# One transformer layer with stick-breaking and dilated attention and gated convolutional FFN

A Trainium2 kernel in Tile, and a series of changes to it. Each change is traced through the code, then its result is given.

The kernel runs one layer over 256 tokens of width 2048 by walking a single list `chunks` of weight pieces: value, query/key, output, up and down projections. For each chunk `ahead` issues loads into five `raw` slots on the sync queue, up to two chunks ahead. One chunk ahead, ScalarE and VectorE split the pieces into `wh` and `wl`, and TensorE accumulates the products in PSUM banks of `ps_mm`. Each attention head is a Python generator that `step()` advances by one segment after every chunk, so head work is interleaved with the projections. RMS norms are applied as scale factors on projection results, for example through `rB`, `rstd1` and `r2B`. Tile derives waits from the order in which the code writes and reads each tile, and frees a slot when the last accessor of its tile is done.

## The inputs

The reference program's inputs, by name, type and shape:

~~~text
x: float32 [1, 256, 2048]
pre_mix_gain: float32 [1, 2048]
post_mix_gain: float32 [1, 2048]
pre_ffn_gain: float32 [1, 2048]
post_ffn_gain: float32 [1, 2048]
w_in: float32 [1, 2048, 6144]
sb_out_gain: float32 [1, 1024]
dil_out_gain: float32 [1, 1024]
w_out: float32 [1, 2048, 2048]
w_up: float32 [1, 2048, 11008]
conv_w: float32 [1, 3, 11008]
conv_b: float32 [1, 11008]
w_down: float32 [1, 5504, 2048]
~~~

## The kernel

This version passes the check below.

~~~python
from contextlib import ExitStack
import numpy as np
import concourse.bass as bass
import concourse.tile as tile
from concourse import mybir
from concourse._compat import with_exitstack
F32 = mybir.dt.float32
F32R = mybir.dt.float32r
BF16 = mybir.dt.bfloat16
AF = mybir.ActivationFunctionType
ALU = mybir.AluOpType
PSUM = bass.MemoryType.PSUM
P = 128
D = 2048
S = 256
KT = D // P
NH = 16
DFF = 5504
FT = DFF // P
EPS = 1e-6
RAW_BUFS = 5
SCALE = 128.0 ** -0.5
NEG = -1e30
C_ID, C_TRI, C_LNC, C_COS, C_SIN, C_MSK, C_END = 0, 128, 256, 640, 896, 1152, 1280
P_PRE, P_HEAD, P_FFN, P_CW, P_CB, P_END = 0, 16, 32, 48, 48 + 258, 48 + 258 + 86
@with_exitstack
def layer_kernel(ctx: ExitStack, tc: tile.TileContext, a, out: bass.AP):
    nc = tc.nc
    V, A, T, G = nc.vector, nc.scalar, nc.tensor, nc.gpsimd
    cpool = ctx.enter_context(tc.tile_pool(name="cpool", bufs=1))
    wpool = ctx.enter_context(tc.tile_pool(name="wpool", bufs=3))
    small = ctx.enter_context(tc.tile_pool(name="small", bufs=4))
    ps_mm = ctx.enter_context(tc.tile_pool(name="ps_mm", bufs=4, space=PSUM))
    ps_at = ctx.enter_context(tc.tile_pool(name="ps_at", bufs=4, space=PSUM))
    HALF = 1024
    def load(src, w):
        raws = []
        for lo in range(0, w, HALF):
            n = min(HALF, w - lo)
            raw = wpool.tile([P, n], F32, tag="raw", name="raw", bufs=RAW_BUFS, padded_shape=[P, HALF])
            nc.sync.dma_start(raw, src[:, lo:lo + n])
            raws.append(raw)
        return raws
    def split(raws):
        parts = []
        for raw in raws:
            n = raw.shape[1]
            wh = wpool.tile([P, n], F32R, tag="wh", name="wh", bufs=4, padded_shape=[P, HALF])
            wl = wpool.tile([P, n], F32R, tag="wl", name="wl", bufs=4, padded_shape=[P, HALF])
            A.copy(wh, raw)
            V.tensor_tensor(wl, raw, wh.bitcast(F32), op=ALU.subtract)
            parts.append((wh, wl))
        return parts
    def mm_stationary(ps, parts, hi, lo):
        for i, (wh, wl) in enumerate(parts):
            for j in range(8):
                k = 8 * i + j
                ws = wh[:, j * P:(j + 1) * P]
                T.matmul(ps, ws, hi[:, k, :], start=(k == 0), stop=False)
                T.matmul(ps, ws, lo[:, k, :], start=False, stop=False)
            for j in range(8):
                k = 8 * i + j
                T.matmul(ps, wl[:, j * P:(j + 1) * P], hi[:, k, :], start=False, stop=(k == KT - 1))
    def mm_moving(ps, parts, hi, lo, k0, first, last):
        for i, (wh, wl) in enumerate(parts):
            n = wh.shape[1] // 512
            for t in range(2):
                ts = slice(t * P, (t + 1) * P)
                for j in range(n):
                    k = k0 + 2 * i + j
                    ws = wh[:, j * 512:(j + 1) * 512]
                    T.matmul(ps[t], hi[:, k, ts], ws, start=(first and i == 0 and j == 0), stop=False)
                    T.matmul(ps[t], lo[:, k, ts], ws, start=False, stop=False)
                for j in range(n):
                    k = k0 + 2 * i + j
                    T.matmul(ps[t], hi[:, k, ts], wl[:, j * 512:(j + 1) * 512], start=False,
                             stop=(last and i == len(parts) - 1 and j == n - 1))
    def rstd_of(v, n):
        l = small.tile([P, n], F32, tag=f"rl{n}", name="rl")
        A.activation(l, v, AF.Ln)
        r0 = small.tile([P, n], F32, tag=f"r0{n}", name="r0")
        A.activation(r0, l, AF.Exp, scale=-0.5)
        q = small.tile([P, n], F32, tag=f"rq{n}", name="rq")
        V.tensor_tensor(q, r0, r0, op=ALU.mult)
        V.tensor_tensor(q, q, v, op=ALU.mult)
        V.tensor_scalar(q, q, -0.5, 1.5, op0=ALU.mult, op1=ALU.add)
        r = small.tile([P, n], F32, tag=f"rr{n}", name="rr")
        V.tensor_tensor(r, r0, q, op=ALU.mult)
        return r
    chunks = []
    for g in range(4):
        for kq in range(4):
            chunks.append(("v", g, kq, a["w_v"][g, kq], 2048))
        for h in range(4 * g, 4 * g + 4):
            for s in range(2):
                chunks.append(("qk", h, s, a["w_qk"][h, s], 2048))
    for c0, c1 in ((0, 1), (2, 3)):
        for c, kqs in ((c0, (0, 1, 2)), (c1, (0, 1, 2)), (c0, (3,)), (c1, (3,))) if c0 == 0 else ((2, (0, 1, 2, 3)), (3, (0, 1, 2, 3))):
            for kq in kqs:
                chunks.append(("out", c, kq, a["w_o"][c, kq], 2048))
    for j in range(FT):
        for s in range(2):
            chunks.append(("up", j, s, a["w_up"][j, s], 2048))
    NDK = (FT + 3) // 4
    for c in range(4):
        for kq in range(NDK):
            n = min(4, FT - 4 * kq)
            chunks.append(("down", c, kq, a["w_dn"][c, :, kq * 2048:kq * 2048 + n * 512], n * 512))
    raws, parts_of = {}, {}
    LOADS, SPLITS = 2, 1
    def ahead(i):
        while len(raws) < min(len(chunks), i + 1 + LOADS):
            j = len(raws)
            raws[j] = load(chunks[j][3], chunks[j][4])
        while len(parts_of) < min(len(chunks), i + 1 + SPLITS):
            j = len(parts_of)
            parts_of[j] = split(raws[j])
        return parts_of[i]
    par = cpool.tile([P, P_END], F32, name="par")
    A.dma_start(par, a["par"])
    cst = cpool.tile([P, C_END], F32, name="cst")
    x1 = cpool.tile([P, 2, D], F32, name="x1")
    hT = [cpool.tile([P, KT, S], F32R, tag=f"hT{i}", name=f"hT{i}") for i in range(2)]
    ident = cst[:, C_ID:C_ID + P]
    phA = tc.tile_pool(name="phA", bufs=2)
    apool = phA.__enter__()
    mix = [apool.tile([P, NH, S], F32R, name=f"mix{i}", bufs=1) for i in range(2)]
    mg = apool.tile([P, 2, D], F32, name="mg", bufs=1)
    gbc = apool.tile([P, D], F32, name="gbc", bufs=1)
    raws[0] = None
    for p4 in range(4):
        xt = wpool.tile([P, 4, S], F32, tag="raw", name="xt", bufs=RAW_BUFS)
        nc.sync.dma_start(xt, a["xT"][:, p4 * 4 * S:(p4 + 1) * 4 * S].rearrange("p (k s) -> p k s", k=4))
        if p4 == 0:
            raws[0] = load(chunks[0][3], chunks[0][4])
        for j in range(4):
            k = 4 * p4 + j
            gp = par[:, P_PRE + k:P_PRE + k + 1]
            A.activation(hT[0][:, k, :], xt[:, j, :], AF.Copy, scale=gp)
            V.scalar_tensor_tensor(hT[1][:, k, :], xt[:, j, :], gp, hT[0][:, k, :].bitcast(F32), op0=ALU.mult, op1=ALU.subtract)
    A.dma_start(cst, a["cst"])
    A.dma_start(x1, a["x"].rearrange("(t p) d -> p t d", p=P))
    negones = cpool.tile([P, P], F32, name="negones")
    G.memset(negones, -1.0)
    ones = cpool.tile([P, P], F32, name="ones")
    G.memset(ones, 1.0)
    idb = cpool.tile([P, P], BF16, name="idb")
    mskb = cpool.tile([P, P], BF16, name="mskb")
    G.tensor_copy(idb, ident)
    G.tensor_copy(mskb, cst[:, C_MSK:C_MSK + P])
    ss = small.tile([P, 2], F32, tag="ssx", name="ssx", bufs=1)
    for t in range(2):
        A.activation(mg[:, t, :], x1[:, t, :], AF.Square, accum_out=ss[:, t:t + 1])
    v0 = small.tile([P, 2], F32, tag="vx", name="vx", bufs=1)
    V.tensor_scalar(v0, ss, 1.0 / D, EPS, op0=ALU.mult, op1=ALU.add)
    r0_ = rstd_of(v0, 2)
    rstd1 = cpool.tile([P, 2], F32, name="rstd1")
    V.tensor_copy(rstd1, r0_)
    def along_rows(r, name):
        ps = ps_at.tile([P, S], F32, tag="at", name=name)
        for t in range(2):
            dg = small.tile([P, P], F32, tag="diag", name="diag", bufs=1)
            V.tensor_scalar(dg, ident, r[:, t:t + 1], None, op0=ALU.mult)
            T.matmul(ps[:, t * P:(t + 1) * P], ones, dg, start=True, stop=True)
        return ps
    rB = apool.tile([P, 2, S], F32, name="rB", bufs=1)
    rps = along_rows(rstd1, "rps")
    V.tensor_scalar(rB[:, 0, :], rps, SCALE, None, op0=ALU.mult)
    V.tensor_copy(rB[:, 1, :], rps)
    cosR = apool.tile([P, 2, S], F32, name="cosR", bufs=1)
    sinR = apool.tile([P, 2, S], F32, name="sinR", bufs=1)
    for s in range(2):
        V.tensor_tensor(cosR[:, s, :], cst[:, C_COS:C_COS + S], rB[:, s, :], op=ALU.mult)
        V.tensor_tensor(sinR[:, s, :], cst[:, C_SIN:C_SIN + S], rB[:, s, :], op=ALU.mult)
    vts = {}
    def finish_head(h, at, den):
        vt = vts[h // 4]
        hc = slice((h % 4) * P, (h % 4 + 1) * P)
        po = ps_at.tile([P, 2, P], F32, tag="at", name="po")
        T.matmul(po[:, 0, :], at[:, 0:P], vt[:, 0, hc], start=True, stop=True)
        T.matmul(po[:, 1, :], at[:, P:2 * P], vt[:, 0, hc], start=True, stop=False)
        T.matmul(po[:, 1, :], at[:, 2 * P:3 * P], vt[:, 1, hc], start=False, stop=True)
        hs = small.tile([P, 2], F32, tag="hs", name="hs")
        for t in range(2):
            jk = apool.tile([P, P], F32, tag="jk", name="jk")
            A.activation(jk, po[:, t, :], AF.Square, accum_out=hs[:, t:t + 1])
        v = small.tile([P, 2], F32, tag="hv", name="hv")
        if den is None:
            V.tensor_scalar(v, hs, 1.0 / P, EPS, op0=ALU.mult, op1=ALU.add)
        else:
            e2 = small.tile([P, 2], F32, tag="e2", name="e2")
            V.scalar_tensor_tensor(e2, den, EPS, den, op0=ALU.mult, op1=ALU.mult)
            V.scalar_tensor_tensor(v, hs, 1.0 / P, e2, op0=ALU.mult, op1=ALU.add)
        r = rstd_of(v, 2)
        on = apool.tile([P, 2, P], F32, tag="on", name="on")
        for t in range(2):
            V.tensor_scalar(on[:, t, :], po[:, t, :], r[:, t:t + 1], None, op0=ALU.mult)
        yield
        pt = ps_at.tile([P, S], F32, tag="at", name="pt")
        for t in range(2):
            T.transpose(pt[:, t * P:(t + 1) * P], on[:, t, :], ident)
        gp = par[:, P_HEAD + h:P_HEAD + h + 1]
        A.activation(mix[0][:, h, :], pt, AF.Copy, scale=gp)
        V.scalar_tensor_tensor(mix[1][:, h, :], pt, gp, mix[0][:, h, :].bitcast(F32), op0=ALU.mult, op1=ALU.subtract)
    def stick_head(h, ps):
        qk = apool.tile([P, 2, S], F32, tag="qk", name="qk", bufs=3)
        V.tensor_tensor(qk, ps, rB, op=ALU.mult)
        yield
        z = ps_at.tile([P, 3 * P], F32, tag="at", name="z")
        T.matmul(z[:, 0:S], qk[:, 1, 0:P], qk[:, 0, :], start=True, stop=False, skip_group_check=True)
        T.matmul(z[:, S:3 * P], qk[:, 1, P:S], qk[:, 0, P:S], start=False, stop=False, skip_group_check=True)
        T.matmul(z[:, 0:P], idb, mskb, start=False, stop=False, skip_group_check=True)
        T.matmul(z[:, S:3 * P], idb, mskb, start=False, stop=True, skip_group_check=True)
        e = apool.tile([P, 3 * P], F32, tag="t15", name="e", bufs=3)
        A.activation(e, z, AF.Abs)
        A.activation(e, e, AF.Exp, scale=-1.0)
        A.activation(e, e, AF.Ln, bias=1.0)
        sp = apool.tile([P, 3 * P], F32, tag="t15", name="sp", bufs=3)
        V.scalar_tensor_tensor(sp, z, 0.0, e, op0=ALU.max, op1=ALU.add)
        yield
        T.matmul(z, cst[:, C_TRI:C_TRI + P], sp, start=False, stop=False, skip_group_check=True)
        T.matmul(z[:, P:S], negones, sp[:, S:3 * P], start=False, stop=True, skip_group_check=True)
        at = apool.tile([P, 3 * P], F32, tag="atw", name="atw", bufs=3)
        A.activation(at, z, AF.Exp)
        yield
        yield from finish_head(h, at, None)
    def dilated_head(h, ps):
        rot = apool.tile([P, 2, S], F32, tag="t2", name="rot", bufs=3)
        A.copy(rot[0:64], ps[64:128])
        A.copy(rot[64:128], ps[0:64])
        qk = apool.tile([P, 2, S], F32, tag="qk", name="qk", bufs=3)
        V.tensor_tensor(qk, ps, cosR, op=ALU.mult)
        V.tensor_tensor(rot, rot, sinR, op=ALU.mult)
        V.tensor_tensor(qk, qk, rot, op=ALU.add)
        yield
        z = ps_at.tile([P, 3 * P], F32, tag="at", name="z")
        T.matmul(z[:, 0:P], qk[:, 0, 0:P], qk[:, 1, 0:P], start=True, stop=True)
        T.matmul(z[:, P:3 * P], qk[:, 0, P:S], qk[:, 1, :], start=True, stop=True)
        sm = apool.tile([P, 3 * P], F32, tag="t15", name="sm", bufs=3)
        m = small.tile([P, 2], F32, tag="m", name="m")
        den = small.tile([P, 2], F32, tag="den", name="den")
        for t, cs in ((0, slice(0, P)), (1, slice(P, 3 * P))):
            V.tensor_tensor_reduce(sm[:, cs], z[:, cs], cst[:, C_LNC + cs.start:C_LNC + cs.stop], scale=1.0, scalar=NEG,
                                   op0=ALU.add, op1=ALU.max, accum_out=m[:, t:t + 1])
        V.tensor_scalar(m, m, -1.0, None, op0=ALU.mult)
        for t, cs in ((0, slice(0, P)), (1, slice(P, 3 * P))):
            A.activation(sm[:, cs], sm[:, cs], AF.Exp, bias=m[:, t:t + 1], accum_out=den[:, t:t + 1])
        yield
        pt = ps_at.tile([P, 3 * P], F32, tag="at", name="ptw")
        for i in range(3):
            T.transpose(pt[:, i * P:(i + 1) * P], sm[:, i * P:(i + 1) * P], ident)
        at = apool.tile([P, 3 * P], F32, tag="atw", name="atw", bufs=3)
        A.copy(at, pt)
        yield
        yield from finish_head(h, at, den)
    class Rows:
        def __init__(self, dst, name):
            self.dst = dst
            self.ss = small.tile([P, 2, 4], F32, tag="ss" + name, name="ss" + name, bufs=1)
        def take(self, ps, t, c):
            cs = slice(c * 512, (c + 1) * 512)
            V.tensor_tensor(self.dst[:, t, cs], ps, gbc[:, cs], op=ALU.mult)
            jk = wpool.tile([P, 512], BF16, tag="jks", name="jks", bufs=1)
            A.activation(jk, ps, AF.Square, accum_out=self.ss[:, t, c:c + 1])
        def rstd(self):
            v = small.tile([P, 2], F32, tag="rv", name="rv")
            for t in range(2):
                jk = small.tile([P, 4], F32, tag="rj", name="rj")
                V.tensor_scalar(jk, self.ss[:, t, :], 1.0 / D, EPS, op0=ALU.mult, op1=ALU.add, accum_out=v[:, t:t + 1])
            return rstd_of(v, 2)
    active = []
    def step():
        for gen in list(active):
            if next(gen, "end") == "end":
                active.remove(gen)
    mm = {}
    rows = None
    up_u = {}
    r2B = None
    yt = None
    phB = None
    conv = None
    for i, (kind, p, s, _, w) in enumerate(chunks):
        parts = ahead(i)
        if kind == "v":
            if s == 0:
                mm["v"] = [ps_mm.tile([P, 512], F32, tag="mm", name="mmv") for _ in range(2)]
            mm_moving(mm["v"], parts, hT[0], hT[1], 4 * s, s == 0, s == 3)
            if s == 3:
                vts[p] = apool.tile([P, 2, 512], F32, tag="vt", name="vt")
                for t in range(2):
                    A.activation(vts[p][:, t, :], mm["v"][t], AF.Copy, scale=rstd1[:, t:t + 1])
        elif kind == "qk":
            if s == 0:
                mm["qk"] = ps_mm.tile([P, 2, S], F32, tag="mm", name="mmqk")
            mm_stationary(mm["qk"][:, s, :], parts, hT[0], hT[1])
            if s == 1:
                active.append(stick_head(p, mm["qk"]) if p < 8 else dilated_head(p, mm["qk"]))
        elif kind == "out":
            if s == 0:
                mm["out", p] = [ps_mm.tile([P, 512], F32, tag="mm", name="mmo") for _ in range(2)]
                if rows is None:
                    nc.sync.dma_start(gbc, a["gpost"][0:1, :].partition_broadcast(P))
                    rows = Rows(mg, "o")
            mm_moving(mm["out", p], parts, mix[0], mix[1], 4 * s, s == 0, s == 3)
            if s == 3:
                for t in range(2):
                    rows.take(mm["out", p][t], t, p)
            if p == 3 and s == 3:
                r = rows.rstd()
                for c in range(4):
                    cs = slice(c * 512, (c + 1) * 512)
                    for t in range(2):
                        V.scalar_tensor_tensor(x1[:, t, cs], mg[:, t, cs], r[:, t:t + 1], x1[:, t, cs], op0=ALU.mult, op1=ALU.add)
                    for b in range(2):
                        pt = ps_at.tile([P, 2, S], F32, tag="at", name="pth")
                        for j in range(2):
                            k = 4 * c + 2 * b + j
                            for t in range(2):
                                T.transpose(pt[:, j, t * P:(t + 1) * P], x1[:, t, k * P:(k + 1) * P], ident)
                        for j in range(2):
                            k = 4 * c + 2 * b + j
                            gp = par[:, P_FFN + k:P_FFN + k + 1]
                            A.activation(hT[0][:, k, :], pt[:, j, :], AF.Copy, scale=gp)
                            V.scalar_tensor_tensor(hT[1][:, k, :], pt[:, j, :], gp, hT[0][:, k, :].bitcast(F32),
                                                   op0=ALU.mult, op1=ALU.subtract)
                ss2 = small.tile([P, 2], F32, tag="ssx", name="ss2", bufs=1)
                for t in range(2):
                    A.activation(mg[:, t, :], x1[:, t, :], AF.Square, accum_out=ss2[:, t:t + 1])
                v2 = small.tile([P, 2], F32, tag="vx", name="v2", bufs=1)
                V.tensor_scalar(v2, ss2, 1.0 / D, EPS, op0=ALU.mult, op1=ALU.add)
                r2 = rstd_of(v2, 2)
                r2B = cpool.tile([P, S], F32, name="r2B")
                V.tensor_copy(r2B, along_rows(r2, "r2ps"))
                phA.__exit__(None, None, None)
                phB = ctx.enter_context(tc.tile_pool(name="phB", bufs=2))
                yt = [phB.tile([P, FT, S], F32R, name=f"yt{i}", bufs=1) for i in range(2)]
        elif kind == "up":
            ps = ps_mm.tile([P, S], F32, tag="mm", name="mmu")
            mm_stationary(ps, parts, hT[0], hT[1])
            f = FT * s + p
            cw = lambda n: par[:, P_CW + 3 * f + n:P_CW + 3 * f + n + 1]
            u = phB.tile([P, S], F32, tag="u", name="u")
            V.tensor_tensor(u, ps, r2B, op=ALU.mult)
            cv = phB.tile([P, S], F32, tag=f"cv{s}", name="cv")
            A.activation(cv, u, AF.Identity, scale=cw(2), bias=par[:, P_CB + f:P_CB + f + 1])
            V.scalar_tensor_tensor(cv[:, 1:], u[:, :S - 1], cw(1), cv[:, 1:], op0=ALU.mult, op1=ALU.add)
            V.scalar_tensor_tensor(cv[:, 2:], u[:, :S - 2], cw(0), cv[:, 2:], op0=ALU.mult, op1=ALU.add)
            if s == 0:
                A.activation(cv, cv, AF.Gelu_apprx_tanh)
                conv = cv
            else:
                V.tensor_tensor(cv, conv, cv, op=ALU.mult)
                A.copy(yt[0][:, p, :], cv)
                V.tensor_tensor(yt[1][:, p, :], cv, yt[0][:, p, :].bitcast(F32), op=ALU.subtract)
        else:
            if s == 0:
                mm["dn"] = [ps_mm.tile([P, 512], F32, tag="mm", name="mmd") for _ in range(2)]
                if p == 0:
                    gbc = cpool.tile([P, D], F32, tag="hT1", name="gbc2", padded_shape=[P, KT * S])
                    nc.sync.dma_start(gbc, a["gpost"][1:2, :].partition_broadcast(P))
                    fg = cpool.tile([P, 2, D], F32, tag="hT0", name="fg")
                    rows = Rows(fg, "d")
            mm_moving(mm["dn"], parts, yt[0], yt[1], 4 * s, s == 0, s == NDK - 1)
            if s == NDK - 1:
                for t in range(2):
                    rows.take(mm["dn"][t], t, p)
                if p == 3:
                    r = rows.rstd()
                    for c in range(4):
                        cs = slice(c * 512, (c + 1) * 512)
                        for t in range(2):
                            V.scalar_tensor_tensor(fg[:, t, cs], fg[:, t, cs], r[:, t:t + 1], x1[:, t, cs], op0=ALU.mult, op1=ALU.add)
                            nc.sync.dma_start(out[t * P:(t + 1) * P, cs], fg[:, t, cs])
        step()
def _constants():
    f32 = np.float32
    c = np.zeros((P, C_END), f32)
    i = np.arange(P)
    c[:, C_ID:C_ID + P] = np.eye(P, dtype=f32)
    c[:, C_TRI:C_TRI + P] = np.where(i[:, None] >= i[None, :], f32(-1), f32(0))
    q, k = np.arange(S)[:, None], np.arange(S)[None, :]
    d = q - k
    n = np.zeros((S, S), np.int64)
    for window, dil in ((128, 1), (512, 4), (2048, 16)):
        n += (d >= 0) & (d % dil == 0) & (d // dil <= window // dil)
    ln = np.where(n > 0, np.log(np.maximum(n, 1)), NEG).astype(f32)
    c[:, C_LNC:C_LNC + P] = ln[:P, :P]
    c[:, C_LNC + P:C_LNC + 3 * P] = ln[P:, :]
    inv = f32(10000.0) ** (-np.arange(0, P, 2, dtype=f32) / f32(P))
    ang = np.arange(S, dtype=f32)[None, :] * inv[:, None].astype(f32)
    c[:, C_COS:C_COS + S] = np.concatenate([np.cos(ang), np.cos(ang)], 0)
    c[:, C_SIN:C_SIN + S] = np.concatenate([-np.sin(ang), np.sin(ang)], 0)
    c[:, C_MSK:C_MSK + P] = np.where(i[:, None] >= i[None, :], f32(NEG), f32(0))
    return c
def _laid_out(inp):
    x = np.asarray(inp["x"])[0]
    w_in = np.asarray(inp["w_in"])[0]
    blk = w_in.reshape(KT, P, 48, P).transpose(2, 1, 0, 3)
    q = np.concatenate([blk[0:8], blk[24:32]], 0)
    k = np.concatenate([blk[8:16], blk[32:40]], 0)
    wv = w_in.reshape(4, 4, P, 12, 512).transpose(3, 0, 2, 1, 4)
    cols = lambda v, n: np.asarray(v).reshape(n, P).T
    heads = np.concatenate([np.asarray(inp["sb_out_gain"])[0], np.asarray(inp["dil_out_gain"])[0]])
    par = np.concatenate([
        cols(inp["pre_mix_gain"], KT), cols(heads, NH), cols(inp["pre_ffn_gain"], KT),
        np.asarray(inp["conv_w"])[0].reshape(3, 2 * FT, P).transpose(2, 1, 0).reshape(P, 6 * FT),
        cols(inp["conv_b"], 2 * FT)], 1)
    arrays = {
        "x": x,
        "xT": x.T.reshape(KT, P, S).transpose(1, 0, 2).reshape(P, KT * S),
        "w_qk": np.stack([q, k], 1).reshape(NH, 2, P, 2048),
        "w_v": np.concatenate([wv[4:6], wv[10:12]], 0).reshape(4, 4, P, 2048),
        "w_o": np.asarray(inp["w_out"])[0].reshape(4, 4, P, 4, 512).transpose(3, 0, 2, 1, 4).reshape(4, 4, P, 2048),
        "w_up": np.asarray(inp["w_up"])[0].reshape(KT, P, 2, FT, P).transpose(3, 2, 1, 0, 4).reshape(FT, 2, P, 2048),
        "w_dn": np.asarray(inp["w_down"])[0].reshape(FT, P, 4, 512).transpose(2, 1, 0, 3).reshape(4, P, FT * 512),
        "par": par,
        "gpost": np.concatenate([np.asarray(inp["post_mix_gain"]), np.asarray(inp["post_ffn_gain"])], 0),
        "cst": _constants(),
    }
    return {n: np.ascontiguousarray(v) for n, v in arrays.items()}
def kernel(**inputs):
    import concourse.bacc as bacc
    from concourse.bass_utils import run_bass_kernel_spmd
    nc = bacc.Bacc("TRN2", target_bir_lowering=False, num_devices=1)
    arrays = _laid_out(inputs)
    aps = {n: nc.dram_tensor(f"in_{n}", v.shape, F32, kind="ExternalInput").ap() for n, v in arrays.items()}
    out = nc.dram_tensor("out_0", (S, D), F32, kind="ExternalOutput").ap()
    with tile.TileContext(nc) as tc:
        layer_kernel(tc, aps, out)
    r = run_bass_kernel_spmd(nc, [{f"in_{n}": v for n, v in arrays.items()}], core_ids=[0])
    return np.asarray(r.results[0]["out_0"]).reshape(1, S, D)
~~~

## The check

Each version is built for the chip and then run in the instruction-level simulator with its race detector on. The run must end, and the outputs must be finite and agree with the reference within bounds. A version can fail by a data race (a PSUM bank conflict among them), a semaphore race, a deadlock, NaN or inf, wrong values, a read of memory that it has not written, or a refusal by the build. The simulator fills memory that was never written with NaN and refuses most reads of bytes that still belong to an earlier tile. Tile gives a tile its slot at its first write; tiles of one tag take their slots in the order in which the code first writes them, while other ready work may be reordered; a deadlock over slots is found when the kernel is built.

## Change 1, to the kernel above

This one passes the check and is taken as given; a later change starts from it.

~~~diff
--- before.py
+++ after.py
@@ -33,10 +33,10 @@
     ps_mm = ctx.enter_context(tc.tile_pool(name="ps_mm", bufs=4, space=PSUM))
     ps_at = ctx.enter_context(tc.tile_pool(name="ps_at", bufs=4, space=PSUM))
     HALF = 1024
-    def load(src, w):
+    def load(src, w, piece=HALF):
         raws = []
-        for lo in range(0, w, HALF):
-            n = min(HALF, w - lo)
+        for lo in range(0, w, piece):
+            n = min(piece, w - lo)
             raw = wpool.tile([P, n], F32, tag="raw", name="raw", bufs=RAW_BUFS, padded_shape=[P, HALF])
             nc.sync.dma_start(raw, src[:, lo:lo + n])
             raws.append(raw)
@@ -62,19 +62,21 @@
                 k = 8 * i + j
                 T.matmul(ps, wl[:, j * P:(j + 1) * P], hi[:, k, :], start=False, stop=(k == KT - 1))
     def mm_moving(ps, parts, hi, lo, k0, first, last):
+        k1 = k0
         for i, (wh, wl) in enumerate(parts):
             n = wh.shape[1] // 512
             for t in range(2):
                 ts = slice(t * P, (t + 1) * P)
                 for j in range(n):
-                    k = k0 + 2 * i + j
+                    k = k1 + j
                     ws = wh[:, j * 512:(j + 1) * 512]
                     T.matmul(ps[t], hi[:, k, ts], ws, start=(first and i == 0 and j == 0), stop=False)
                     T.matmul(ps[t], lo[:, k, ts], ws, start=False, stop=False)
                 for j in range(n):
-                    k = k0 + 2 * i + j
+                    k = k1 + j
                     T.matmul(ps[t], hi[:, k, ts], wl[:, j * 512:(j + 1) * 512], start=False,
                              stop=(last and i == len(parts) - 1 and j == n - 1))
+            k1 += n
     def rstd_of(v, n):
         l = small.tile([P, n], F32, tag=f"rl{n}", name="rl")
         A.activation(l, v, AF.Ln)
@@ -106,11 +108,13 @@
         for kq in range(NDK):
             n = min(4, FT - 4 * kq)
             chunks.append(("down", c, kq, a["w_dn"][c, :, kq * 2048:kq * 2048 + n * 512], n * 512))
-    raws, parts_of = {}, {}
+    raws, parts_of, between = {}, {}, {}
     LOADS, SPLITS = 2, 1
     def ahead(i):
         while len(raws) < min(len(chunks), i + 1 + LOADS):
             j = len(raws)
+            if j in between:
+                nc.sync.dma_start(*between[j])
             raws[j] = load(chunks[j][3], chunks[j][4])
         while len(parts_of) < min(len(chunks), i + 1 + SPLITS):
             j = len(parts_of)
~~~

## Change 2, on top of change 1

~~~diff
--- before.py
+++ after.py
@@ -120,8 +120,9 @@
             j = len(parts_of)
             parts_of[j] = split(raws[j])
         return parts_of[i]
+    A.preload_act_table_set("natural_log_exp_and_others")
+    gpre = cpool.tile([P, KT], F32, name="gpre")
     par = cpool.tile([P, P_END], F32, name="par")
-    A.dma_start(par, a["par"])
     cst = cpool.tile([P, C_END], F32, name="cst")
     x1 = cpool.tile([P, 2, D], F32, name="x1")
     hT = [cpool.tile([P, KT, S], F32R, tag=f"hT{i}", name=f"hT{i}") for i in range(2)]
@@ -131,35 +132,42 @@
     mix = [apool.tile([P, NH, S], F32R, name=f"mix{i}", bufs=1) for i in range(2)]
     mg = apool.tile([P, 2, D], F32, name="mg", bufs=1)
     gbc = apool.tile([P, D], F32, name="gbc", bufs=1)
-    raws[0] = None
-    for p4 in range(4):
-        xt = wpool.tile([P, 4, S], F32, tag="raw", name="xt", bufs=RAW_BUFS)
-        nc.sync.dma_start(xt, a["xT"][:, p4 * 4 * S:(p4 + 1) * 4 * S].rearrange("p (k s) -> p k s", k=4))
-        if p4 == 0:
-            raws[0] = load(chunks[0][3], chunks[0][4])
-        for j in range(4):
-            k = 4 * p4 + j
-            gp = par[:, P_PRE + k:P_PRE + k + 1]
-            A.activation(hT[0][:, k, :], xt[:, j, :], AF.Copy, scale=gp)
-            V.scalar_tensor_tensor(hT[1][:, k, :], xt[:, j, :], gp, hT[0][:, k, :].bitcast(F32), op0=ALU.mult, op1=ALU.subtract)
-    A.dma_start(cst, a["cst"])
-    A.dma_start(x1, a["x"].rearrange("(t p) d -> p t d", p=P))
+    xt = mg.rearrange("p t d -> p (t d)").rearrange("p (k s) -> p k s", k=KT)
+    def load_x(lo, hi):
+        nc.sync.dma_start(xt[:, lo:hi, :], a["xT"][:, lo * S:hi * S].rearrange("p (k s) -> p k s", k=hi - lo))
+    def split_x(lo, hi):
+        for k in range(lo, hi):
+            gp = gpre[:, k:k + 1]
+            A.activation(hT[0][:, k, :], xt[:, k, :], AF.Copy, scale=gp)
+            V.scalar_tensor_tensor(hT[1][:, k, :], xt[:, k, :], gp, hT[0][:, k, :].bitcast(F32), op0=ALU.mult, op1=ALU.subtract)
+    raws[0], parts_of[0] = [], []
+    for k in range(4):
+        raws[0] += load(chunks[0][3][:, k * 512:(k + 1) * 512], 512)
+        load_x(k, k + 1)
+        if k == 0:
+            nc.sync.dma_start(gpre, a["par"][:, P_PRE:P_PRE + KT])
+        split_x(k, k + 1)
+        parts_of[0] += split(raws[0][k:k + 1])
+    for i in range(1, 4):
+        load_x(4 * i, 4 * i + 4)
+        raws[i] = load(chunks[i][3], chunks[i][4])
+        split_x(4 * i, 4 * i + 4)
+        if i == 1:
+            parts_of[1] = split(raws[1])
+    between[4] = (x1[:, 0, :], a["x"][0:P, :])
+    between[5] = (x1[:, 1, :], a["x"][P:S, :])
+    between[6] = (cst, a["cst"])
+    between[7] = (par, a["par"])
     negones = cpool.tile([P, P], F32, name="negones")
     G.memset(negones, -1.0)
     ones = cpool.tile([P, P], F32, name="ones")
     G.memset(ones, 1.0)
     idb = cpool.tile([P, P], BF16, name="idb")
     mskb = cpool.tile([P, P], BF16, name="mskb")
-    G.tensor_copy(idb, ident)
-    G.tensor_copy(mskb, cst[:, C_MSK:C_MSK + P])
-    ss = small.tile([P, 2], F32, tag="ssx", name="ssx", bufs=1)
-    for t in range(2):
-        A.activation(mg[:, t, :], x1[:, t, :], AF.Square, accum_out=ss[:, t:t + 1])
-    v0 = small.tile([P, 2], F32, tag="vx", name="vx", bufs=1)
-    V.tensor_scalar(v0, ss, 1.0 / D, EPS, op0=ALU.mult, op1=ALU.add)
-    r0_ = rstd_of(v0, 2)
+    rB = apool.tile([P, 2, S], F32, name="rB", bufs=1)
+    cosR = apool.tile([P, 2, S], F32, name="cosR", bufs=1)
+    sinR = apool.tile([P, 2, S], F32, name="sinR", bufs=1)
     rstd1 = cpool.tile([P, 2], F32, name="rstd1")
-    V.tensor_copy(rstd1, r0_)
     def along_rows(r, name):
         ps = ps_at.tile([P, S], F32, tag="at", name=name)
         for t in range(2):
@@ -167,15 +175,21 @@
             V.tensor_scalar(dg, ident, r[:, t:t + 1], None, op0=ALU.mult)
             T.matmul(ps[:, t * P:(t + 1) * P], ones, dg, start=True, stop=True)
         return ps
-    rB = apool.tile([P, 2, S], F32, name="rB", bufs=1)
-    rps = along_rows(rstd1, "rps")
-    V.tensor_scalar(rB[:, 0, :], rps, SCALE, None, op0=ALU.mult)
-    V.tensor_copy(rB[:, 1, :], rps)
-    cosR = apool.tile([P, 2, S], F32, name="cosR", bufs=1)
-    sinR = apool.tile([P, 2, S], F32, name="sinR", bufs=1)
-    for s in range(2):
-        V.tensor_tensor(cosR[:, s, :], cst[:, C_COS:C_COS + S], rB[:, s, :], op=ALU.mult)
-        V.tensor_tensor(sinR[:, s, :], cst[:, C_SIN:C_SIN + S], rB[:, s, :], op=ALU.mult)
+    def first_norm():
+        G.tensor_copy(idb, ident)
+        G.tensor_copy(mskb, cst[:, C_MSK:C_MSK + P])
+        ss = small.tile([P, 2], F32, tag="ssx", name="ssx", bufs=1)
+        for t in range(2):
+            A.activation(gbc, x1[:, t, :], AF.Square, accum_out=ss[:, t:t + 1])
+        v0 = small.tile([P, 2], F32, tag="vx", name="vx", bufs=1)
+        V.tensor_scalar(v0, ss, 1.0 / D, EPS, op0=ALU.mult, op1=ALU.add)
+        V.tensor_copy(rstd1, rstd_of(v0, 2))
+        rps = along_rows(rstd1, "rps")
+        V.tensor_scalar(rB[:, 0, :], rps, SCALE, None, op0=ALU.mult)
+        V.tensor_copy(rB[:, 1, :], rps)
+        for s in range(2):
+            V.tensor_tensor(cosR[:, s, :], cst[:, C_COS:C_COS + S], rB[:, s, :], op=ALU.mult)
+            V.tensor_tensor(sinR[:, s, :], cst[:, C_SIN:C_SIN + S], rB[:, s, :], op=ALU.mult)
     vts = {}
     def finish_head(h, at, den):
         vt = vts[h // 4]
@@ -284,6 +298,8 @@
     yt = None
     phB = None
     conv = None
+    late = None
+    LATE = 2
     for i, (kind, p, s, _, w) in enumerate(chunks):
         parts = ahead(i)
         if kind == "v":
@@ -291,9 +307,20 @@
                 mm["v"] = [ps_mm.tile([P, 512], F32, tag="mm", name="mmv") for _ in range(2)]
             mm_moving(mm["v"], parts, hT[0], hT[1], 4 * s, s == 0, s == 3)
             if s == 3:
-                vts[p] = apool.tile([P, 2, 512], F32, tag="vt", name="vt")
+                late = LATE if p == 0 else 0
+        if kind in ("v", "qk") and late is not None:
+            if late == 0:
+                g = p // 4 if kind == "qk" else p
+                if g == 0:
+                    first_norm()
+                vts[g] = apool.tile([P, 2, 512], F32, tag="vt", name="vt")
                 for t in range(2):
-                    A.activation(vts[p][:, t, :], mm["v"][t], AF.Copy, scale=rstd1[:, t:t + 1])
+                    A.activation(vts[g][:, t, :], mm["v"][t], AF.Copy, scale=rstd1[:, t:t + 1])
+                late = None
+            else:
+                late -= 1
+        if kind == "v":
+            pass
         elif kind == "qk":
             if s == 0:
                 mm["qk"] = ps_mm.tile([P, 2, S], F32, tag="mm", name="mmqk")
~~~

The change loads `xT` into `mg` in pieces interleaved with the first weights, moves the `x1`, `cst` and `par` loads into `between`, and defers the first normalisation to `first_norm`. Two things are to be checked: whether `first_norm` runs after its inputs are loaded and before `stick_head` reads `rB`, and whether the `raw`, `wh` and `wl` slots can be freed in the order written.

`raws` starts with four entries and `ahead(i)` loads through chunk i + 2, so `between[4]` to `between[7]` are issued by `ahead(2)` to `ahead(5)`: both halves of `x1`, then `cst`, then `par`. `late` is set to 2 at i = 3 and falls to 1 there, then to 0 at i = 4. `first_norm()` runs at i = 5, after `ahead(5)`. The first `stick_head` is appended later in that iteration and reads `rB` in the closing `step()`. `split_x` takes its gains from `gpre`, and `par` is first read by `finish_head`, further on.

Chunk 0 puts four 512-column pieces into four of the five `raw` slots, and chunk 1's first tile takes the fifth. The next four tiles reuse slots that the four chunk-0 splits free. Chunk 3's second tile waits for the split of chunk 1's first tile, which needs a fifth `wh` and `wl`. Those free after the six matmuls of chunk 0's first part at i = 0. These matmuls need only `hT` block 0, that part and two `ps_mm` slots not yet used, all ready without chunk 1 or 3, so no circle closes.

Verdict: it passes the check.

Result: the version passed the check.

## Change 3, on top of change 2

~~~diff
--- before.py
+++ after.py
@@ -120,9 +120,8 @@
             j = len(parts_of)
             parts_of[j] = split(raws[j])
         return parts_of[i]
-    A.preload_act_table_set("natural_log_exp_and_others")
-    gpre = cpool.tile([P, KT], F32, name="gpre")
     par = cpool.tile([P, P_END], F32, name="par")
+    A.dma_start(par, a["par"])
     cst = cpool.tile([P, C_END], F32, name="cst")
     x1 = cpool.tile([P, 2, D], F32, name="x1")
     hT = [cpool.tile([P, KT, S], F32R, tag=f"hT{i}", name=f"hT{i}") for i in range(2)]
@@ -132,32 +131,19 @@
     mix = [apool.tile([P, NH, S], F32R, name=f"mix{i}", bufs=1) for i in range(2)]
     mg = apool.tile([P, 2, D], F32, name="mg", bufs=1)
     gbc = apool.tile([P, D], F32, name="gbc", bufs=1)
-    xt = mg.rearrange("p t d -> p (t d)").rearrange("p (k s) -> p k s", k=KT)
-    def load_x(lo, hi):
-        nc.sync.dma_start(xt[:, lo:hi, :], a["xT"][:, lo * S:hi * S].rearrange("p (k s) -> p k s", k=hi - lo))
-    def split_x(lo, hi):
-        for k in range(lo, hi):
-            gp = gpre[:, k:k + 1]
-            A.activation(hT[0][:, k, :], xt[:, k, :], AF.Copy, scale=gp)
-            V.scalar_tensor_tensor(hT[1][:, k, :], xt[:, k, :], gp, hT[0][:, k, :].bitcast(F32), op0=ALU.mult, op1=ALU.subtract)
-    raws[0], parts_of[0] = [], []
-    for k in range(4):
-        raws[0] += load(chunks[0][3][:, k * 512:(k + 1) * 512], 512)
-        load_x(k, k + 1)
-        if k == 0:
-            nc.sync.dma_start(gpre, a["par"][:, P_PRE:P_PRE + KT])
-        split_x(k, k + 1)
-        parts_of[0] += split(raws[0][k:k + 1])
-    for i in range(1, 4):
-        load_x(4 * i, 4 * i + 4)
-        raws[i] = load(chunks[i][3], chunks[i][4])
-        split_x(4 * i, 4 * i + 4)
-        if i == 1:
-            parts_of[1] = split(raws[1])
-    between[4] = (x1[:, 0, :], a["x"][0:P, :])
-    between[5] = (x1[:, 1, :], a["x"][P:S, :])
-    between[6] = (cst, a["cst"])
-    between[7] = (par, a["par"])
+    raws[0] = None
+    for p4 in range(4):
+        xt = wpool.tile([P, 4, S], F32, tag="raw", name="xt", bufs=RAW_BUFS)
+        nc.sync.dma_start(xt, a["xT"][:, p4 * 4 * S:(p4 + 1) * 4 * S].rearrange("p (k s) -> p k s", k=4))
+        if p4 == 0:
+            raws[0] = load(chunks[0][3], chunks[0][4])
+        for j in range(4):
+            k = 4 * p4 + j
+            gp = par[:, P_PRE + k:P_PRE + k + 1]
+            A.activation(hT[0][:, k, :], xt[:, j, :], AF.Copy, scale=gp)
+            V.scalar_tensor_tensor(hT[1][:, k, :], xt[:, j, :], gp, hT[0][:, k, :].bitcast(F32), op0=ALU.mult, op1=ALU.subtract)
+    A.dma_start(cst, a["cst"])
+    A.dma_start(x1, a["x"].rearrange("(t p) d -> p t d", p=P))
     negones = cpool.tile([P, P], F32, name="negones")
     G.memset(negones, -1.0)
     ones = cpool.tile([P, P], F32, name="ones")
~~~

The change restores the earlier opening, with `xt` tiles in the `raw` slots and `par`, `cst` and `x1` loaded from the scalar queue, and keeps the deferred `first_norm`. Two things are to be checked: whether `first_norm` finds `x1` and `cst` written with no entries in `between`, and whether the five `raw` slots serve the `xt` tiles and the chunk loads in the order written.

`A.dma_start(cst, a["cst"])` and `A.dma_start(x1, ...)` stand before the chunk loop and fill both tiles whole, both token halves of `x1` included. `first_norm` reads them at i = 5: `late` is 2 and becomes 1 at i = 3, then 0 at i = 4. Tile makes those reads wait for the two DMAs, and an empty `between` withholds nothing. `rB` is written in that call, ahead of the `step()` that starts the first `stick_head`.

The `raw` tiles come as the first `xt`, two halves of chunk 0, then the second and third `xt`: five slots. The fourth `xt` can take the slot of the first, whose readers wait for no later tile, only for its own load, `par` and each other. `ahead(0)` finds one entry in `raws` and loads chunks 1 and 2, four tiles. Three slots can come from the second, third and fourth `xt`; at least one must come from chunk 0's halves, so from `split(raws[0])`. `split(raws[0])` stands after those loads in the code but needs no `raw` slot, only two of the four free `wh` and `wl` slots, so it can go first. Chunk 1's split takes the other two, and chunk 2's waits for chunk 0's matmuls.

Verdict: it passes the check.

Result: the version passed the check.

## Change 4, on top of change 2

~~~diff
--- before.py
+++ after.py
@@ -299,7 +299,7 @@
     phB = None
     conv = None
     late = None
-    LATE = 2
+    LATE = 3
     for i, (kind, p, s, _, w) in enumerate(chunks):
         parts = ahead(i)
         if kind == "v":
~~~

The change raises `LATE` from 2 to 3, so that `first_norm` and the first scaling into `vts` run one chunk later. Two things are to be checked: whether `rB` is written before the first `stick_head` multiplies by it, and whether `vts[0]` is set and `mm["v"]` still intact when `finish_head` and the scaling need them.

`chunks` opens with four value chunks, i = 0 to 3, and head 0's two query/key chunks follow at i = 4 and 5. At i = 3 `late` is set to 3 and the `else` branch lowers it to 2 in the same iteration. It falls to 1 at i = 4 and to 0 at i = 5. Only at i = 6 does `late == 0` hold on entry, so `first_norm()` is called there.

At i = 5, however, `s == 1` appends `stick_head(0, ...)`, and the `step()` that ends the iteration runs its first segment, `V.tensor_tensor(qk, ps, rB, op=ALU.mult)`. The only writers of `rB` are the two VectorE lines in `first_norm`, an iteration later. The read has no earlier write to wait for, and Tile keeps the later writes behind it. The multiply takes in bytes that nothing has written.

The second place holds: `vts[0]` is set at i = 6 and `finish_head` first reads it at i = 8. `mm["v"]` and head 0's tile fill three of four `ps_mm` slots until then.

Verdict: it reads memory that it has not written, or goes out of bounds.

Result: the version read memory that it had not written, or went out of bounds.

~~~text
RuntimeError: Attempt to read data for sbuf tensor rB_174 (id: 42) accessed memory that's uninitialized
~~~
